# A change to a kernel

A Trainium2 kernel in raw Bass. Each change is traced through the code before it is run; then its result is given, and at the end why.

## The inputs

From the reference program:

~~~python
D_MODEL = 1024
BATCH = 1
SEQ = 1024
DEPTH = 1
DEC_BATCH = 8
DEC_SEQ = 4
PAST_LEN = 1024
PAGE_SIZE = 128
HEAD_DIM = 64
MIX_W = D_MODEL
ATT_W = MIX_W // 2
SB_HEADS = ATT_W // HEAD_DIM
SB_BIAS_INIT = -7.0
CONV_CH = MIX_W - ATT_W
CONV_WIDTH = 31
IN_W = 3 * ATT_W + 2 * CONV_CH
Q_BLOCK = 128
N_EXPERTS = 16
N_EXPERT_GROUPS = 4
EXPERTS_PER_GROUP = N_EXPERTS // N_EXPERT_GROUPS
TOP_K = 2
D_EXPERT = D_MODEL // 2
EPS = 1e-6
kernel_name = 'hymba_stickbreak_conformer_moe_step'
_drawn_inputs = setup_inputs
def setup_inputs(seed: int = 0) -> dict:
    key = jax.random.key(seed)
    ks = jax.random.split(key, 32)
    f32 = jnp.float32
    n_pages = PAST_LEN // PAGE_SIZE
    n_used = DEC_BATCH * n_pages
    n_pool = n_used + n_used // 4
    nrm = lambda k, shape, s: jax.random.normal(k, shape, f32) * s
    page_table = jax.random.permutation(ks[5], n_pool)[:n_used].reshape(DEC_BATCH, n_pages).astype(jnp.int32)
    return {
        'x_prompt': nrm(ks[0], (BATCH, SEQ, D_MODEL), 1.0),
        'x_sample': nrm(ks[1], (DEC_BATCH, DEC_SEQ, D_MODEL), 1.0),
        'cache_k': nrm(ks[2], (DEPTH, n_pool, PAGE_SIZE, SB_HEADS, HEAD_DIM), 1.0),
        'cache_v': nrm(ks[3], (DEPTH, n_pool, PAGE_SIZE, SB_HEADS, HEAD_DIM), 1.0),
        'state_conv': nrm(ks[4], (DEPTH, DEC_BATCH, CONV_WIDTH - 1, CONV_CH), 0.5),
        'page_table': page_table,
        'c_prompt': nrm(ks[6], (BATCH, D_MODEL), 1.0),
        'c_sample': nrm(ks[7], (DEC_BATCH, D_MODEL), 1.0),
        'w_ada': nrm(ks[8], (DEPTH, D_MODEL, 6 * D_MODEL), 0.5 * D_MODEL ** -0.5),
        'b_ada': nrm(ks[9], (DEPTH, 6 * D_MODEL), 0.02),
        'norm_mix': 1.0 + nrm(ks[10], (DEPTH, D_MODEL), 0.05),
        'norm_ffn': 1.0 + nrm(ks[11], (DEPTH, D_MODEL), 0.05),
        'w_in': nrm(ks[12], (DEPTH, D_MODEL, IN_W), D_MODEL ** -0.5),
        'q_norm': 1.0 + nrm(ks[13], (DEPTH, HEAD_DIM), 0.05),
        'k_norm': 1.0 + nrm(ks[14], (DEPTH, HEAD_DIM), 0.05),
        'sb_bias': SB_BIAS_INIT + nrm(ks[25], (DEPTH, SB_HEADS), 0.1),
        'conv_w': nrm(ks[15], (DEPTH, CONV_WIDTH, CONV_CH), CONV_WIDTH ** -0.5),
        'conv_b': nrm(ks[16], (DEPTH, CONV_CH), 0.02),
        'conv_ln_g': 1.0 + nrm(ks[17], (DEPTH, CONV_CH), 0.05),
        'conv_ln_b': nrm(ks[18], (DEPTH, CONV_CH), 0.02),
        'w_out': nrm(ks[19], (DEPTH, MIX_W, D_MODEL), MIX_W ** -0.5),
        'w_router': nrm(ks[20], (D_MODEL, N_EXPERTS), D_MODEL ** -0.5),
        'b_router': nrm(ks[21], (N_EXPERTS,), 0.01),
        'w_gate': nrm(ks[22], (DEPTH, N_EXPERTS, D_MODEL, D_EXPERT), D_MODEL ** -0.5),
        'w_up': nrm(ks[23], (DEPTH, N_EXPERTS, D_MODEL, D_EXPERT), D_MODEL ** -0.5),
        'w_down': nrm(ks[24], (DEPTH, N_EXPERTS, D_EXPERT, D_MODEL), D_EXPERT ** -0.5),
    }
def setup_inputs(seed=0):
    import zlib
    import numpy as np
    out = dict(_drawn_inputs(seed))
    spreads = {}
    factors = {'cache_k': 7.533,
     'cache_v': 5.912,
     'q_norm': 8.0,
     'sb_bias': 6.979,
     'conv_b': 5.156,
     'conv_ln_g': 4.128,
     'conv_ln_b': 8.0}
    for name, (base, spread) in spreads.items():
        noise = np.random.default_rng([zlib.crc32(name.encode()), seed]).standard_normal(out[name].shape)
        drawn = base * np.exp(spread * noise) if base else spread * noise
        out[name] = jnp.asarray(drawn.astype(out[name].dtype))
    for name, factor in factors.items():
        out[name] = (out[name] * factor).astype(out[name].dtype)
    return out
~~~

## The kernel

This version passes the check below. Parts that the changes do not touch are left out, as marked.

~~~python
from contextlib import ExitStack
import concourse.bass as bass
from concourse import mybir
F32 = mybir.dt.float32
BF16 = mybir.dt.bfloat16
I32 = mybir.dt.int32
ALU = mybir.AluOpType
ACT = mybir.ActivationFunctionType
AX_X = mybir.AxisListType.X
P = 128
EPS = 1e-6
NEG = -1.0e30
# ... lines 13 to 18 left out
    def wait(self, back=0):
# ... lines 20 to 25 left out
def decoder_step(nc, x_prompt, x_sample, cache_k, cache_v, state_conv, page_table, c_prompt, c_sample,
# ... lines 27 to 30 left out
    SEQ, D = x_prompt.shape[1:]
# ... lines 32 to 39 left out
    E, _, F = w_gate.shape[1:]
# ... lines 41 to 43 left out
    NTP = SEQ // P
    NT = NTP + 1
    TOK = SEQ + NS
    NPAIR = H // 2
# ... lines 48 to 50 left out
    UR = P // 2
# ... lines 52 to 63 left out
    qT_d = nc.dram_tensor("qT_d", [NPAIR, P, SEQ], F32).ap()
    kT_d = nc.dram_tensor("kT_d", [NPAIR, P, SEQ], F32).ap()
# ... lines 66 to 79 left out
    with ctx:
# ... lines 81 to 93 left out
        before = sb("before", [P, P], BF16)
# ... lines 95 to 151 left out
        bank = ctx.enter_context(nc.psum_tensor("bank", [P, 8, 512], F32))
# ... lines 153 to 176 left out
        GX = TAIL + SEQ
# ... lines 178 to 193 left out
        WIDE = (SEQ, SEQ // 2)
# ... lines 195 to 202 left out
        oT = big[:, O0:].rearrange("p (c n) -> p c n", c=NPAIR)
# ... lines 204 to 330 left out
        names = ("c_in const_in pool_const c_sig c_silu cT_ps cT_sb st_ps st_sb ada_used rows_done late_used "
# ... lines 332 to 334 left out
                 "qk_mm keep_done sig_done scan_done a_done at_ps at_sb pv_mm o_sb w_attn_in w_conv_in "
# ... lines 336 to 340 left out
        S = {n: sem(n) for n in names}
# ... lines 342 to 411 left out
        def stage_pair(eng, pair):
            s = pair % 2
            eng.dma_start(stage[:, s, 0, :], qT_d[pair]).then_inc(stage_in[s], 16)
            eng.dma_start(stage[:, s, 1, :], kT_d[pair]).then_inc(stage_in[s], 16)
            eng.dma_start(stage[:, s, 2, :].rearrange("p (b n) -> p b n", b=NTP),
                          vp_out[:, pair * P:(pair + 1) * P].rearrange("(b p) n -> p b n", p=P))\
                .then_inc(stage_in[s], 16)
        block = ctx.enter_context(nc.Block())
        QB_ORDER = [qb for i in range(NTP // 2) for qb in (NTP - 1 - i, i)]
        U = NPAIR * NTP
        CYCLES = U // 2
        assert NTP == 8 and NPG == 8 and DB == 8 and CYCLES == 2 * DB and KS == 2 * PAGE
        def unit(u):
            return u // NTP, QB_ORDER[u % NTP]
        def keys(u):
            return (QB_ORDER[u % NTP] + 1) * P
        SUB = [(u, b0, min(b0 + 4, QB_ORDER[u % NTP] + 1)) for u in range(U)
               for b0 in range(QB_ORDER[u % NTP] // 4 * 4, -1, -4)]
        assert all([SUB[3 * c + i][0] for i in range(3)] == [2 * c, 2 * c, 2 * c + 1] for c in range(CYCLES))
        def subs_before(u):
            return sum(k < u for k, _, _ in SUB)
        PAGES = {c: (list(range(8)) if c == 0 else list(range(4 * (c + 1), 4 * (c + 2))) if c + 1 < CYCLES else [])
                 for c in range(CYCLES)}
        ROUND = []
        for c in range(CYCLES):
# ... lines 437 to 442 left out
            if c == CYCLES - 2:
                ROUND += [("m", 0)]
        ROUND += [("a", 2 * (3 * CYCLES - 1) + h) for h in range(2)]
        TURN_BANK = {item: 4 + i % 2 for i, item in enumerate(ROUND)}
        @block.sync
        def _(sp):
# ... lines 449 to 534 left out
            def stage_first():
                n = SEQ - P
# ... lines 537 to 621 left out
            def store_h2(t):
# ... lines 623 to 625 left out
                else:
                    sp.dma_start(h2_d[SEQ:TOK, :].rearrange("b (j n) -> j b n", j=4), h2[t % 2][:, 0:AC])\
# ... lines 628 to 656 left out
            for t in range(NT):
                if t == NBT + 2:
                    sp.wait_ge(S["pv_mm"], U)
# ... lines 660 to 740 left out
        def _(pool):
# ... lines 742 to 810 left out
            y_smp = cvT[:, :, SEQ:TOK].rearrange("p c (b n) -> p c b n", b=DB)
# ... lines 812 to 839 left out
            pool.wait_ge(S["pv_mm"], U)
# ... lines 841 to 863 left out
            for s in range(NEB):
                pool.indirect_dma_start(out=xb[:, s, :], out_offset=None, in_=yp, in_offset=rows_at(eo_col[:, s:s + 1]),
                                        bounds_check=SEQ - 1, **FAR).then_inc(xb_in[s], EARLY)
# ... lines 867 to 876 left out
            def gather_out(t, s, cols, before=None):
# ... lines 878 to 886 left out
                pool.indirect_dma_start(out=xb[:, s, :], out_offset=None, in_=yp, in_offset=rows_at(o_col[:, s, 0:1]),
                                        bounds_check=SEQ - 1, **FAR).then_inc(xb_in[s], 16)
# ... lines 889 to 893 left out
            def scatter_prompt(s):
                pool.indirect_dma_start(out=yp, out_offset=rows_at(o_col[:, s, 0:1]), in_=xb[:, s, :], in_offset=None,
                                        bounds_check=SEQ - 1, **FAR).then_inc(out_st[s], 16)
# ... lines 897 to 901 left out
            for s in range(NEB):
                pool.wait_ge(S["e_done"], N0["e_done"] + s + 1)
                pool.indirect_dma_start(out=yp, out_offset=rows_at(eo_col[:, s:s + 1]), in_=ye[:, s, :], in_offset=None,
                                        bounds_check=SEQ - 1, **FAR).then_inc(out_st[s], EARLY)
# ... lines 906 to 940 left out
        def _(act):
# ... lines 942 to 945 left out
            nc.scalar.activation(cT[:, :, 0:1 + DB],
                                 bank[:, 0, 0:KD * 16].rearrange("p (k n) -> p k n", k=KD)[:, :, 0:1 + DB],
                                 ACT.Copy).then_inc(S["cT_sb"], 1)
            act.wait_ge(S["grow_ps"], N0["grow_ps"] + 1)
            nc.scalar.activation(grow, bank[:, 1, 0:AC], ACT.Copy).then_inc(S["grow_sb"], 1)
# ... lines 951 to 957 left out
            def norm_x(t):
                act.wait_ge(S["x_rstd"], t + 1)
                act.wait_ge(S["x_sq"], t + 1)
                nc.scalar.activation(hrow[:, t % 2, :], xt[:, t % 2, :], ACT.Copy,
# ... lines 962 to 975 left out
            def evac_taps():
                act.wait_ge(S["st_ps"], 1)
                nc.scalar.activation(cw[:, :, 0:CW + 3],
                                     bank[:, 7, 0:NCH * 64].rearrange("p (k n) -> p k n", k=NCH)[:, :, 0:CW + 3],
                                     ACT.Copy).then_inc(S["st_sb"], 1)
                nc.scalar.activation(nbb[:, :], bb[:, :], ACT.Copy, scale=-1.0)
                nc.scalar.activation(nbs[:, :], bs[:, :], ACT.Copy, scale=-1.0)
            def evac_state(j):
                act.wait_ge(S["st_ps"], j + 2)
                for ch in range(NCH):
                    nc.scalar.activation(
                        glu_s[:, ch, 4 * j:4 * j + 4, 0:TAIL],
                        bank[:, 7, ch * 120:(ch + 1) * 120].rearrange("p (b n) -> p b n", b=4),
                        ACT.Copy).then_inc(S["st_sb"], 1)
            def evac_post(t):
                if t < NTP:
                    act.wait_ge(S["post_ps"], 3 * t + 1)
                    nc.scalar.activation(glu_x[:, :, TAIL + t * P:TAIL + (t + 1) * P],
                                         bank[:, 7, :].rearrange("p (k n) -> p k n", k=NCH), ACT.Copy)\
                        .then_inc(S["glu_sb"], 1)
                    for j, (dst, done) in enumerate(((qT_t, "q_sb"), (kT_t, "k_sb"))):
# ... lines 997 to 999 left out
                        nc.scalar.activation(dst, bank[:, 5 + j, :], ACT.Copy).then_inc(S[done], 1)
                    if t == NTP - 1:
                        for w, own in ((0, qT_t), (1, kT_t), (2, v_t[:, t % 2, :])):
                            if w < 2:
                                act.wait_ge(S[("q_sb", "k_sb")[w]], NTP)
                            nc.scalar.activation(stage[:, 0, w, SEQ - P:SEQ], own[:, 0:P], ACT.Copy)\
                                .then_inc(S["own_staged"], 1)
                else:
                    act.wait_ge(S["post_ps"], 3 * t + 3)
                    nc.scalar.activation(glu_s[:, :, :, TAIL:],
                                         bank[:, 7, 0:P].rearrange("p (c b n) -> p c b n", c=NCH, b=DB),
                                         ACT.Copy).then_inc(S["glu_sb"], 1)
                    for j, (dst, done) in enumerate(((qTs, "q_sb"), (kTs, "k_sb"))):
                        nc.scalar.activation(dst[:, :, :],
                                             bank[:, 5 + j, 0:P].rearrange("p (k n) -> p k n", k=NPAIR),
                                             ACT.Copy).then_inc(S[done], 1)
# ... lines 1016 to 1022 left out
            for t in range(NTP):
# ... lines 1024 to 1035 left out
                    square_x(t + 2)
                act.wait_ge(S["mm_chunk"], NCHUNK * t + 4)
                if t >= 1:
                    act.wait_ge(S["qk_scaled"], t)
                nc.scalar.activation(sq_t, flat[:, 0:1024], ACT.Square).then_inc(S["qk_sq"], 1)
                if t == 1:
                    evac_state(0)
                act.wait_ge(S["mm_chunk"], NCHUNK * t + 5)
                if t >= 2:
                    act.wait_ge(kv_st[s], 32 * (t // 2))
                nc.scalar.activation(v_t[:, s, :], bank[:, 4 if t >= 1 else 2, :], ACT.Copy).then_inc(S["v_done"], 1)
                if t == 1:
                    evac_state(1)
                if t + 2 < NT:
                    norm_x(t + 2)
            s = NTP % 2
            act.wait_ge(S["mm_chunk"], MM_ALL)
            act.wait_ge(S["glu_done"], NTP - 1)
            nc.scalar.activation(sg_t[:, s, 0:P], bank[:, 3, P:2 * P], ACT.Sigmoid).then_inc(S["sg_done"], 1)
            act.wait_ge(S["qk_scaled"], NTP)
            nc.scalar.activation(sq_t[:, 0:2 * P], bank[:, 0, 0:2 * P], ACT.Square).then_inc(S["qk_sq"], 1)
            nc.scalar.activation(smp_v, bank[:, 0, 2 * P:3 * P], ACT.Copy).then_inc(S["v_done"], 1)
            evac_post(NTP - 1)
            evac_post(NT - 1)
            def sigmoids(i):
                keeps(i)
                sigs(i)
            def keeps(i):
                u, b0, b1 = SUB[i]
                K, w = keys(u), u % 2
                pair, _ = unit(u)
                first = WIDE[w] - K + b0 * P
                n = (b1 - b0) * P
                for h in range(2):
                    act.wait_ge(S["qk_mm"], 2 * i + h + 1)
                    if u >= 2:
                        moved = i % 3 == 0 and u % NTP == 0
                        act.wait_ge(S["a_done"], 2 * (i - 2 if moved else i - 3) + h + 1)
                    nc.scalar.activation(keep[w][h][:, first:first + n], bank[:, 2 * (i % 2) + h, 0:n],
                                         ACT.Sigmoid, scale=-(HD ** -0.5),
                                         bias=nbb[:, 2 * pair + h:2 * pair + h + 1]).then_inc(S["keep_done"], 1)
            def sigs(i):
                u, b0, b1 = SUB[i]
                w = u % 2
                pair, _ = unit(u)
                n = (b1 - b0) * P
                for h in range(2):
                    if u >= 2:
                        act.wait_ge(S["at_ps"], 2 * (i - 3) + h + 1)
                    nc.scalar.activation(sig[w][h][:, b0 * P:b1 * P], bank[:, 2 * (i % 2) + h, 0:n], ACT.Sigmoid,
                                         scale=HD ** -0.5, bias=bb[:, 2 * pair + h:2 * pair + h + 1])\
                        .then_inc(S["sig_done"], 1)
            def evac_aT(i):
                u, b0, b1 = SUB[i]
                if u >= 2:
                    act.wait_ge(S["pv_mm"], u - 1)
                for h in range(2):
                    act.wait_ge(S["at_ps"], 2 * i + h + 1)
                    nc.scalar.activation(aT[u % 2][h][:, b0 * P:b1 * P], bank[:, TURN_BANK["a", 2 * i + h], 0:(b1 - b0) * P],
                                         ACT.Copy).then_inc(S["at_sb"], 1)
            def evac_page(n):
                if n == 0:
                    act.wait_ge(kv_st[0], 32 * (NTP // 2))
                    act.wait_ge(kv_st[1], 32 * (NTP // 2) + 16)
                act.wait_ge(S["kt_ps"], 8 + n + 1)
                act.wait_ge(S["s_mm"], n // NPG)
                g = n % NPG
                nc.scalar.activation(kT[:, :, g * P:(g + 1) * P],
                                     bank[:, TURN_BANK["k", n], :].rearrange("p (c n) -> p c n", c=NPAIR),
                                     ACT.Copy).then_inc(S["kt_act"], 1)
            def sigmoids_s(b):
                act.wait_ge(S["s_mm"], b + 1)
                act.wait_ge(S["s_at"], b)
                act.wait_ge(S["s_a"], b)
                for dst, scale, bias, done in ((keep_s, -(HD ** -0.5), nbs, "s_keep"), (sig_s, HD ** -0.5, bs, "s_sig")):
                    nc.scalar.activation(dst[:, 0:KS], bank[:, 7, 0:KS], ACT.Sigmoid, scale=scale, bias=bias[:, :])\
                        .then_inc(S[done], 1)
                    nc.scalar.activation(dst[3 * NS:, KS:KS + DS], bank[3 * NS:, 7, KS:KS + DS], ACT.Sigmoid,
                                         scale=scale, bias=bias[3 * NS:, :]).then_inc(S[done], 1)
            def evac_o_all(b):
                act.wait_ge(S["s_pv"], b + 2)
                act.wait_ge(S["s_o_ps"], b)
                nc.scalar.activation(o_all, bank[:, 7, 0:P], ACT.Copy).then_inc(S["s_o_all"], 1)
# ... lines 1119 to 1125 stand in the diff
                if j >= 1:
                    act.wait_ge(S["ln_sum2"], N0["ln_sum2"] + j)
                nc.scalar.activation(ln_a[:, :, 0:n], cvT[:, :, c0:c0 + n], ACT.Square).then_inc(S["ln_sq"], 1)
            sigmoids(0)
            for c in range(CYCLES):
                if c in (1, 5, 9):
                    if c == 1:
                        act.wait_ge(S["qkT_st"], 32 * NTP)
                        act.wait_ge(kv_st[1], 32 * (NTP // 2) + 16)
                    else:
                        act.wait_ge(S["pv_mm"], 2 * c - 2)
                    stage_pair(act, (c + 3) // 4)
                keeps(3 * c + 1)
                if c >= 1:
                    evac_aT(3 * c - 1)
                sigs(3 * c + 1)
                if c >= 1:
                    evac_o(2 * c - 2)
                keeps(3 * c + 2)
                for n in PAGES[c][0:2]:
                    evac_page(n)
                sigs(3 * c + 2)
                evac_aT(3 * c)
                for n in PAGES[c][2:]:
                    evac_page(n)
                evac_aT(3 * c + 1)
                if c + 1 < CYCLES:
                    keeps(3 * c + 3)
                if c >= 1:
                    evac_o(2 * c - 1)
                if c + 1 < CYCLES:
                    sigs(3 * c + 3)
                else:
                    ln_square(0)
                if c % 2 == 0:
                    sigmoids_s(c // 2)
                else:
                    evac_o_all(c // 2)
            evac_aT(3 * CYCLES - 1)
            evac_o(U - 2)
            evac_o(U - 1)
            def ln_gate(j):
                c0, n = LN_COLS[j]
                act.wait_ge(S["ln_norm"], N0["ln_norm"] + j + 1)
                if j >= 1:
                    act.wait_ge(S["ln_done"], N0["ln_done"] + j)
                for ch in range(NCH):
                    nc.scalar.activation(ln_b[:, ch, 0:n], cvT[:, ch, c0:c0 + n], ACT.Sigmoid,
                                         scale=cw[:, ch, CW + 1:CW + 2], bias=cw[:, ch, CW + 2:CW + 3])\
                        .then_inc(S["ln_sig"], 1)
            def square(t):
                act.wait_ge(S["x1_done"], N0["x1_done"] + t + 1)
                if 1 <= t < NTP:
                    act.wait_ge(S["x2_var"], N0["x2_var"] + t)
                n, at, squares = (D, 4, sqx) if t < NTP else (AC, 5, ln_s[0])
                nc.scalar.activation(squares[:, 0:n], x1[:, t % 3, 0:n], ACT.Square, accum_out=st[:, at:at + 1])\
                    .then_inc(S["x2_sq"], 1)
            def strip_logits(t):
                n = P if t < NTP else NS
                act.wait_ge(S["lgT_ps"], N0["lgT_ps"] + t + 1)
                if t >= 2:
                    act.wait_ge(S["lg_mm"], t - 1)
                nc.scalar.activation(lgT[:, t % 2, 0:n], lg_strip[:, t % 2, 0:n], ACT.Copy).then_inc(S["lgT_sb"], 1)
            def evac_xe(s):
                act.wait_ge(S["e_xps"], N0["e_xps"] + s + 1)
                for j in range(2):
                    nc.scalar.activation(xeT[:, s, 4 * j:4 * j + 4, :],
                                         bank[:, XE_BANKS[s][j], :].rearrange("p (k n) -> p k n", k=4), ACT.Copy)\
                        .then_inc(S["e_xsb"], 1)
            def early_sigmoid(s):
                act.wait_ge(S["e_gu"], N0["e_gu"] + s + 1)
                nc.scalar.activation(acte[:, s, :], bank[:, EG_BANK[s], :], ACT.Sigmoid).then_inc(S["e_sig"], 1)
            def evac_acte(s):
                act.wait_ge(S["e_aps"], N0["e_aps"] + s + 1)
                nc.scalar.activation(acteT[:, s, :, :], bank[:, EA_BANK[s], :].rearrange("p (k n) -> p k n", k=KF), ACT.Copy)\
                    .then_inc(S["e_asb"], 1)
            ln_gate(0)
            for t in range(NT):
                if t < NTP - 1:
                    square(t)
                if t == NBT:
                    act.wait_ge(S["e_z"], N0["e_z"] + 1)
                    nc.scalar.activation(b_e, b_z, ACT.Exp).then_inc(S["e_exp"], 1)
                if t == NTP - 2:
                    square(NTP - 1)
                    evac_xe(0)
                act.wait_ge(S["h2_ps"], N0["h2_ps"] + t + 1)
                if t < NTP:
                    for j in range(2):
                        nc.scalar.activation(h2T[:, t % 2, 4 * j:4 * j + 4, :],
                                             bank[:, 4 + j, :].rearrange("p (k n) -> p k n", k=4), ACT.Copy)\
                            .then_inc(S["h2T_sb"], 1)
                else:
                    nc.scalar.activation(h2T[:, t % 2, 0:2, :], bank[:, 4, 0:2 * P].rearrange("p (k n) -> p k n", k=2),
                                         ACT.Copy).then_inc(S["h2T_sb"], 2)
                for j, at in LN_AT.items():
                    if t == at:
                        ln_square(j)
                    if t == at + 1:
                        ln_gate(j)
                if t == LN_AT[2] + 1:
                    nc.scalar.activation(st[:, 60:61], mhalf[:, 0:1], ACT.Exp)
                if t == NBT + 1:
                    act.wait_ge(S["e_hot"], N0["e_hot"] + 1)
                    nc.scalar.activation(b_at32, b_at, ACT.Copy).then_inc(S["e_hot32"], 1)
                if t == NTP - 2:
                    square(NTP)
                    evac_xe(1)
                if t < NTP - 1:
                    strip_logits(t)
            strip_logits(NT - 2)
            strip_logits(NT - 1)
            act.wait_ge(S["z_ready"], N0["z_ready"] + 1)
            nc.scalar.activation(r_e, r_z, ACT.Exp).then_inc(S["exp_ready"], 1)
            for s in range(NEB):
                early_sigmoid(s)
            evac_acte(0)
            act.wait_ge(S["hot_ready"], N0["hot_ready"] + 1)
            nc.scalar.activation(at_row32, at_row, ACT.Copy).then_inc(S["row32_ready"], 1)
            act.wait_ge(S["eq_ready"], 1)
            nc.scalar.activation(tile_id[:, :, 0, :], tile_id[:, :, 2, :], ACT.Copy, scale=part[:, 0:1])\
                .then_inc(S["part_ready"], 1)
            evac_acte(1)
            def turned_lo(s):
                nc.scalar.activation(xgT[:, s, 0:4, :],
                                     bank[:, 4, :].rearrange("p (k n) -> p k n", k=4), ACT.Copy)\
# ... lines 1252 to 1260 left out
            def turned_act(t, d):
                act.wait_ge(S["aT_ps"], t + 1)
                act.wait_ge(S["y_mm"], 2 * t + 2)
                nc.scalar.activation(actT[:, d, :, :], bank[:, 4, :].rearrange("p (k n) -> p k n", k=KF), ACT.Copy)\
# ... lines 1265 to 1277 left out
            for hf in range(2):
                act.wait_ge(S["aT_ps"], last + 1 + hf)
                nc.scalar.activation(actT[:, 1, 2 * hf:2 * hf + 2, :],
                                     bank[:, 4 + hf, 2 * P * hf:2 * P * (hf + 1)].rearrange("p (k n) -> p k n", k=2), ACT.Copy)\
                    .then_inc(S["aT_sb"], 1)
        @block.tensor
        def _(pe):
# ... lines 1285 to 1418 left out
                        mm.then_inc(S["mm_chunk"], 1)
                if k == KD - 2:
                    turn_h(1)
            for t in range(1, NTP):
                s = t % 2
                pe.wait_ge(S["hT_sb"], 2 * t + 2)
                for n, (cc, freed) in enumerate(zip(CHUNKS, ("glu_done", "glu_done", "qk_scaled", "qk_scaled",
                                                             "v_done"))):
                    pe.wait_ge(S[freed], t)
                    if cc < 2:
                        pe.wait_ge(S["qk_sq"], t)
                    if cc == 4:
                        pe.wait_ge(S["sg_done"], t)
                        pe.wait_ge(S["v_done"], t)
                    if cc == 2:
                        pe.wait_ge(S["sg_done"], t + 1)
                    for k in range(KD):
                        mm = pe.matmul(bank[:, 4 if cc == 2 else cc, :], hT[:, s, k, :], w_in_sb[:, k, cc * 512:(cc + 1) * 512],
                                       start=(k == 0), stop=(k == KD - 1))
                    mm.then_inc(S["mm_chunk"], 1)
                    if t == 1 and n == 0:
                        turn_taps()
                    if n == 1:
                        turn_post(t - 1)
                    if n == 2:
                        turn_h(t + 1)
                    if t == 1 and n >= 3:
                        turn_state(n - 3)
                    for m in late_chunks(t, n):
                        ada_late(m)
            sample_chunks()
            turn_post(NTP - 1)
            turn_post(NTP)
            pe.wait_ge(S["qk_var"], NT)
            pe.wait_ge(S["late_rows"], NADA - 2)
            pe.wait_ge(S["mm_chunk"], MM_ALL)
            pe.sem_inc(S["kt_ps"], 8)
            pe.sem_inc(S["s_pv"], 1)
            def scores(i):
                u, b0, b1 = SUB[i]
                pair, qb = unit(u)
                s, n = pair % 2, (b1 - b0) * P
                if u % NTP == 0 and b1 > qb:
                    pe.wait_ge(stage_in[s], 48 * (pair // 2 + 1))
                if u == 0:
                    pe.wait_ge(S["own_staged"], N0["own_staged"] + 3)
                if i >= 2:
                    pe.wait_ge(S["sig_done"], 2 * (i - 1))
                own = b1 > qb
                for h in range(2):
                    mm = pe.matmul(bank[:, 2 * (i % 2) + h, 0:n], stage[64 * h:64 * h + 64, s, 0, qb * P:(qb + 1) * P],
                                   stage[64 * h:64 * h + 64, s, 1, b0 * P:b1 * P], start=True, stop=not own)
                    if not own:
                        mm.then_inc(S["qk_mm"], 1)
                if own:
                    for h in range(2):
                        pe.matmul(bank[:, 2 * (i % 2) + h, n - P:n], identb[:, :], causal[:, :],
                                  start=False, stop=True).then_inc(S["qk_mm"], 1)
            def turn_bank_free(item):
                at = ROUND.index(item)
                if at >= 2:
                    kind, n = ROUND[at - 2]
                    if kind == "a":
                        pe.wait_ge(S["at_sb"], n + 1)
                    elif kind == "k":
                        pe.wait_ge(S["kt_act"], n + 1)
                    else:
                        pe.wait_ge(S["ln_cent"], N0["ln_cent"] + 1)
                else:
                    pe.wait_ge(S["q_sb"], NT)
            def turn_a(i):
                u, b0, b1 = SUB[i]
                for h in range(2):
                    pe.wait_ge(S["a_done"], 2 * i + h + 1)
                    turn_bank_free(("a", 2 * i + h))
                    for kb in range(b0, b1):
                        mm = pe.transpose(bank[:, TURN_BANK["a", 2 * i + h], (kb - b0) * P:(kb - b0 + 1) * P],
                                          sig[u % 2][h][:, kb * P:(kb + 1) * P], identf[:, :])
                    mm.then_inc(S["at_ps"], 1)
            def values(u):
# ... lines 1499 to 1509 stand in the diff
            def turn_page(n):
                b, g = n // NPG, n % NPG
                pe.wait_ge(k_in[g], K0 + 16 * (b + 1))
                turn_bank_free(("k", n))
                for p in range(NPAIR):
                    mm = pe.transpose(bank[:, TURN_BANK["k", n], p * P:(p + 1) * P], k_pg[g][:, p * P:(p + 1) * P],
                                      identf[:, :])
                mm.then_inc(S["kt_ps"], 1)
            def scores_s(b):
                pe.wait_ge(S["kt_act"], NPG * (b + 1))
                if b == 0:
                    pe.wait_ge(S["qbd_done"], 1)
                    pe.wait_ge(S["glu_sb"], NT)
                else:
                    pe.wait_ge(S["s_o"], 2 * b)
                for p in range(NPAIR):
                    for j in range(4):
                        pe.matmul(bank[NS * j:NS * (j + 1), 7, 0:KS], q_bd[:, b, p, :], kT[:, p, j * KS:(j + 1) * KS],
                                  start=(p == 0), stop=(p == NPAIR - 1))
                for p in range(NPAIR):
                    pe.matmul(bank[3 * NS:, 7, KS:KS + DS], q_bd[:, b, p, :], kTs[:, p, b * DS:(b + 1) * DS],
                              start=(p == 0), stop=False)
                pe.matmul(bank[3 * NS:, 7, KS:KS + DS], q_of_row[:, :, :].rearrange("p h i -> p (h i)"),
                          causal[0:DS, 0:DS], start=False, stop=True).then_inc(S["s_mm"], 1)
            def turn_a_s(b):
                pe.wait_ge(S["s_a"], b + 1)
                for i in range(2):
                    pe.transpose(bank[:, 7, i * P:(i + 1) * P], sig_s[:, i * P:(i + 1) * P], identf[:, :])
                pe.transpose(bank[0:DS, 7, 2 * P:3 * P], sig_s[:, KS:KS + DS], identf[:, :]).then_inc(S["s_at"], 1)
            def values_s(b):
                pe.wait_ge(S["v_in"], 16 * (NPG + 1) * (b + 1))
                pe.wait_ge(S["s_at_sb"], 2 * (b + 1))
                for g in range(NPG):
                    i, j = g % 2, g // 2
                    for p in range(NPAIR):
                        pe.matmul(bank[NS * p:NS * (p + 1), 7, 0:P], aT_s[:, i * P + NS * j:i * P + NS * (j + 1)],
                                  v_pg[:, g, p * P:(p + 1) * P], start=(g == 0), stop=False)
                for p in range(NPAIR):
                    mm = pe.matmul(bank[NS * p:NS * (p + 1), 7, 0:P], aT_s[0:DS, 2 * P + 3 * NS:3 * P],
                                   v_new[:, p * P:(p + 1) * P], start=False, stop=True)
                mm.then_inc(S["s_pv"], 1)
            def strips_to_o(b):
                pe.wait_ge(S["s_o_all"], b + 1)
                pe.matmul(bank[:, 7, 0:NS], o_all, own_rows[:, :], start=True, stop=True).then_inc(S["s_o_ps"], 1)
            def ln_mean(j, out_bank):
                n = LN_COLS[j][1]
                pe.wait_ge(S["ln_sum"], N0["ln_sum"] + LN_SUMMED[j])
                if j >= 1:
                    pe.wait_ge(S["ln_norm"], N0["ln_norm"] + j)
                pe.matmul(bank[:, out_bank, 0:n], mean_of[:, :], ln_s[j][:, 0:n], start=True, stop=True)\
                    .then_inc(S["ln_mean"], 1)
            pe.wait_ge(S["qk_scaled"], NT)
            pe.wait_ge(S["v_done"], NT)
            scores(0)
            turn_sample_qk()
            for c in range(CYCLES):
                u, b = 2 * c, c // 2
                scores(3 * c + 1)
# ... lines 1568 to 1573 stand in the diff
                elif c >= 2:
                    strips_to_o(b - 1)
                for n in PAGES[c][0:2]:
                    turn_page(n)
# ... lines 1578 to 1585 stand in the diff
                if c % 2 == 0:
                    scores_s(b)
                else:
                    values_s(b)
                if c == CYCLES - 2:
                    turn_bank_free(("m", 0))
                    ln_mean(0, TURN_BANK["m", 0])
            turn_a(3 * CYCLES - 1)
            values(U - 2)
            strips_to_o(DB - 1)
            values(U - 1)
            MIX_AT = {t: max(u for u in range(U) if unit(u)[1] == t) + 1 for t in range(NTP)}
            def mix(t, part, halves=(0, 1), ks=(0, NPAIR)):
                if part == 0:
                    pe.wait_ge(S["o_sb"], MIX_AT[t])
                    if t >= 2:
                        pe.wait_ge(S["x1_tmp"], N0["x1_tmp"] + t - 1)
                    if t == 0:
                        pe.wait_ge(S["sig_done"], 2 * len(SUB))
                        pe.wait_ge(S["w_attn_in"], 16 + 16 * NPAIR)
                else:
                    pe.wait_ge(S["ln_done"], N0["ln_done"] + t // 4 + 1)
                    if t == 0:
                        pe.wait_ge(S["w_conv_in"], 16 + 16 * NPAIR)
                cat = oT if part == 0 else cvT
                for cc in halves:
                    for k in range(part * NPAIR + ks[0], part * NPAIR + ks[1]):
                        mm = pe.matmul(bank[:, 2 * (t % 2) + cc, :], cat[:, k % NPAIR, t * P:(t + 1) * P],
                                       w_out_sb[:, k, cc * 512:(cc + 1) * 512], start=(k == 0), stop=(k == KD - 1))
                if part == 1 and halves[-1] == 1:
                    mm.then_inc(S["mix_mm"], 1)
            def mix_sample():
                pe.wait_ge(S["x1_tmp"], N0["x1_tmp"] + NTP - 1)
                pe.wait_ge(S["s_o"], 2 * DB)
                pe.wait_ge(S["ln_done"], N0["ln_done"] + 3)
                for k in range(KD):
                    cat = oT if k < NPAIR else cvT
                    for j in range(4):
                        mm = pe.matmul(bank[NS * j:NS * (j + 1), 0, 0:AC], cat[:, k % NPAIR, SEQ:TOK],
                                       w_out_sb[:, k, AC * j:AC * (j + 1)], start=(k == 0), stop=(k == KD - 1))
                mm.then_inc(S["mix_mm"], 1)
            def row_sum():
                pe.wait_ge(S["x2_sq"], N0["x2_sq"] + NT)
                pe.wait_ge(S["e_xsb"], N0["e_xsb"] + 2)
                pe.matmul(bank[:, 1, 0:1], strip_sum[:, :], st[:, 5:6], start=True, stop=True).then_inc(S["row_sum"], 1)
            def ln_var(j):
                pe.wait_ge(S["ln_sum2"], N0["ln_sum2"] + j + 1)
                if j == 0:
                    pe.wait_ge(S["s_o"], 2 * DB)
                for i, (c0, n) in enumerate(LN_BLOCKS[j]):
                    mm = pe.matmul(bank[0:n, 7, i:i + 1], ln_s[j][:, c0:c0 + n], mean_of[:, 0:1], start=True, stop=True)
                mm.then_inc(S["ln_var"], 1)
            def ln_spread(j):
                n = LN_BLOCKS[j][0][1]
                pe.wait_ge(S["ln_diag"], N0["ln_diag"] + LN_DIAGS[j])
                pe.matmul(bank[:, 7, 0:LN_COLS[j][1]], mean_of[0:n, :], ln_d[0:n, 0:LN_COLS[j][1]], start=True, stop=True)\
                    .then_inc(S["ln_bc"], 1)
            def route(t):
                pe.wait_ge(S["h2_done"], N0["h2_done"] + t + 1)
                if t >= 1:
                    pe.wait_ge(S["h2T_sb"], 2 * t)
                for k in range(KD if t < NTP else 2):
                    mm = pe.transpose(bank[:, 4 + k // 4, (k % 4) * P:(k % 4 + 1) * P], h2[t % 2][:, k * P:(k + 1) * P],
                                      identf[:, :])
                mm.then_inc(S["h2_ps"], 1)
            def router_strips(t):
                pe.wait_ge(S["h2T_sb"], 2 * t + 2)
                for i in range(KD // 4):
                    for j in range(4):
                        k = KD // 4 * j + i
                        n, turned = (P, h2T[:, t % 2, k, :]) if t < NTP else \
                            (NS, h2T[:, t % 2, k % 2, NS * (k // 2):NS * (k // 2 + 1)])
                        mm = pe.matmul(lg_strip[NS * j:NS * j + E, t % 2, 0:n], wr[:, k, :], turned,
                                       start=(i == 0), stop=(i == KD // 4 - 1))
                mm.then_inc(S["lgT_ps"], 1)
            def router_sum(t):
                n = P if t < NTP else NS
                pe.wait_ge(S["lgT_sb"], N0["lgT_sb"] + t + 1)
                pe.matmul(bank[0:n, 6, t * E:(t + 1) * E], lgT[:, t % 2, 0:n], strip_sum[:, 0:E], start=True, stop=True)\
                    .then_inc(S["lg_mm"], 1)
            def early_ranks():
                pe.wait_ge(S["e_mask"], N0["e_mask"] + 1)
                pe.wait_ge(S["ln_norm"], N0["ln_norm"] + 3)
                ranks = bank[:, 7, 0:(NBT + 1) * E]
                pe.matmul(ranks, before[:, :], b_maskb, start=True, stop=False)
                for t in range(NBT):
                    mm = pe.matmul(ranks[:, (t + 1) * E:].rearrange("p (t e) -> p t e", e=E), onesb[:, :],
                                   b_maskb[:, t * E:(t + 1) * E].unsqueeze(1).broadcast_to([P, NBT - t, E]),
                                   start=False, stop=(t == NBT - 1))
                mm.then_inc(S["e_rank"], 1)
            def early_slots():
                pe.wait_ge(S["e_hot"], N0["e_hot"] + 1)
                for t in range(NBT):
                    pe.matmul(bank[:, 7, 128:128 + 2 * NEB].rearrange("p (w n) -> p w n", w=2), b_at[:, t, :], b_id[:, t, :, :],
# ... lines 1680 to 1781 left out
            def to_slots(out, rows, cols, split):
                for a in range(2 * NT):
                    n = cols(a).shape[-1]
                    for half, c0, c1 in ((slice(0, UR), 0, split), (slice(UR, P), split, n)):
                        mm = pe.matmul(out[half, :, 0:c1 - c0], rows[:, a, :], cols(a)[:, :, c0:c1],
# ... lines 1787 to 1805 left out
            def gate_or_up(s, w, k0, k1, held=None):
                w_sb = (wg_sb, wu_sb)[w]
                held = held or (w_sb[:, 0, :, :], w_sb[:, 1, :, :])
                for k in range(k0, k1):
                    for x in range(2):
                        half = slice(UR * x, UR * (x + 1))
                        mm = pe.matmul(bank[half, 2 * s + w, :], xgT[:, s, k, half], held[x][:, k, :],
# ... lines 1813 to 1818 left out
            def down(s, w):
                for k in range(KF):
                    for x in range(2):
                        half = slice(UR * x, UR * (x + 1))
                        mm = pe.matmul(bank[half, 6 + w, :], actT[:, s, k, half], wd_sb[:, x, k, w * 512:(w + 1) * 512],
# ... lines 1824 to 1876 left out
            def last_up(hf, k0, k1):
                f = slice(F // 2 * hf, F // 2 * (hf + 1))
                for k in range(k0, k1):
                    for x in range(2):
                        half = slice(UR * x, UR * (x + 1))
                        mm = pe.matmul(bank[half, LAST_UP[hf], f], xgT[:, 1, k, half], wu_sb[:, x, k, f],
# ... lines 1883 to 1889 left out
            def last_down(hf, w):
                for k in (2 * hf, 2 * hf + 1):
                    for x in range(2):
                        half = slice(UR * x, UR * (x + 1))
                        mm = pe.matmul(bank[half, 6 + w, :], actT[:, 1, k, half], wd_sb[:, x, k, w * 512:(w + 1) * 512],
# ... lines 1895 to 1913 left out
        def _(dve):
# ... lines 1915 to 1946 left out
            def early_rows(hf):
                half = slice(P * hf, P * hf + P)
                dve.wait_ge(S["ada_used"], 2 * KD * (hf + 1))
                dve.wait_ge(S["grow_sb"], N0["grow_sb"] + 1)
                c.put(V.tensor_copy(mrow[:, 0, half], bank[:, 5 * hf, 0:P]))
                V.scalar_tensor_tensor(mrow[:, 1, half], bank[:, 5 * hf, P:2 * P], 1.0, grow[:, half], ALU.add, ALU.mult)\
# ... lines 1953 to 1960 left out
            def conv_taps(pair, chs, t0, t1):
                n0 = pair * 2 * P
                if t0 == 0:
                    dve.wait_ge(S["glu_sb"], 2 * pair + 2)
# ... lines 1965 to 2098 left out
            def evac_o_s(b):
                dve.wait_ge(S["s_o_ps"], b + 1)
                own = bank[:, 7, 0:NPAIR * 2 * DS].rearrange("p (c n) -> p c n", c=NPAIR)
                for hh in range(2):
                    pp = slice(64 * hh, 64 * hh + 64)
                    V.tensor_copy(oT[pp, :, SEQ + b * DS:SEQ + (b + 1) * DS], own[pp, :, DS * hh:DS * hh + DS])\
                        .then_inc(S["s_o"], 1)
            def conv_tap(tap):
                n0 = SEQ - 2 * P
                for ch in range(NCH):
                    out, x = cvT[:, ch, n0:SEQ], glu_x[:, ch, n0 + tap:SEQ + tap]
# ... lines 2110 to 2125 left out
            TAPS_BY = [max(cy, min(2 * cy - 4, CYCLES + cy - 6)) for cy in range(CYCLES + 1)]
            assert TAPS_BY[-1] == CW - 5
            for cy in range(CYCLES):
# ... lines 2129 to 2141 left out
                if cy == CYCLES - 1:
# ... lines 2143 to 2148 left out
                if cy == CYCLES - 2:
# ... lines 2150 to 2362 left out
            def early_combine(s):
# ... lines 2364 to 2366 left out
                for h in range(2):
                    half = slice(512 * h, 512 * (h + 1))
                    c.put(V.tensor_tensor(ye[:, s, half], bank[:, EY_BANK[s] + h, :], gate_row[:, 0, half], ALU.mult))
# ... lines 2370 to 2496 left out
            def experts_of(n, held):
                ends = r_cmp[:, 0:2 * n * E].rearrange("p (x t e) -> p x t e", x=2, e=E)
                for x, unit in ((0, r_au), (1, r_bu)):
                    m = min(n, unit.shape[1])
                    c.wait(back=2)
                    c.put(V.tensor_tensor(ends[:, x, 0:m], row(r_end, m, E),
                                          unit[:, 0:m].unsqueeze(2).broadcast_to([P, m, E]), ALU.is_le))
# ... lines 2504 to 2573 left out
            for half, n in ((slice(0, UR), MT), (slice(UR, P), MB)):
                c.put(V.tensor_copy(r_tok[half, 0:n], bank[half, 2, 0:n]))
            for half, n in ((slice(0, UR), MT), (slice(UR, P), MB)):
                c.wait(back=1)
                c.put(V.scalar_tensor_tensor(r_tok[half, 0:n], bank[half, 2, MT:MT + n], float(P), r_tok[half, 0:n],
# ... lines 2579 to 2582 left out
            c.put(V.tensor_scalar(r_smp, r_tok, float(SEQ + P), None, ALU.is_ge))
# ... lines 2584 to 2586 left out
            c.put(V.tensor_scalar(r_t2, r_tok, float(SEQ + P), FAR_ROW, ALU.is_lt, ALU.mult))
            c.put(V.scalar_tensor_tensor(r_far, r_tok, -float(P), r_far, ALU.add, ALU.add))
            c.wait(back=1)
            c.put(V.scalar_tensor_tensor(r_t2, r_tok, -float(SEQ + P), r_t2, ALU.add, ALU.add))
# ... lines 2591 to 2617 left out
            def combine(t, d, nth):
                dve.wait_ge(S["y_mm"], 2 * t + 6)
                dve.wait_ge(grow_in[d], 16 * nth)
                for h in range(2):
                    half = slice(512 * h, 512 * (h + 1))
                    c.put(V.tensor_tensor(y_t[:, d, half], bank[:, 6 + h, :], gate_row[:, d, half], ALU.mult))
# ... lines 2624 to 2654 left out
            for h in range(2):
                half = slice(512 * h, 512 * (h + 1))
                dve.wait_ge(S["y_mm"], 2 * last + 5 + h)
                settle(dve)
                c.put(V.tensor_tensor(y_t[:, 1, half], bank[:, 6 + h, :], gate_row[:, 1, half], ALU.mult))
                c.wait()
                V.tensor_tensor(xb[:, 1, half], y_t[:, 1, half], xb[:, 1, half], ALU.add).then_inc(S["y_done"], 1)
# ... lines 2662 to 2688 left out
~~~

## The check

Each version is built for the chip and then run in the instruction-level simulator with its race detector on. The run must end, and the outputs must be finite and agree with the reference within bounds. A version can fail by a data race, a semaphore race, a deadlock, NaN or inf, wrong values, a read of memory that it has not written, or a refusal by the build. The simulator fills memory that was never written with NaN and refuses most reads of bytes that still belong to an earlier tile.

## Change 1, to the kernel above

~~~diff
--- before.py
+++ after.py
@@ -1119,7 +1119,8 @@
             def evac_o(u):
                 pair, qb = unit(u)
                 act.wait_ge(S["pv_mm"], u + 1)
-                nc.scalar.activation(oT[:, pair, qb * P:(qb + 1) * P], bank[:, 6, 0:P], ACT.Copy).then_inc(S["o_sb"], 1)
+                nc.scalar.activation(oT[:, pair, qb * P:(qb + 1) * P], bank[:, 6, u % 2 * P:(u % 2 + 1) * P], ACT.Copy)\
+                    .then_inc(S["o_sb"], 1)
             def ln_square(j):
                 c0, n = LN_COLS[j]
                 act.wait_ge(S["ln_cent"], N0["ln_cent"] + j + 1)
@@ -1499,11 +1500,11 @@
                 pair, qb = unit(u)
                 s = pair % 2
                 pe.wait_ge(S["at_sb"], 2 * subs_before(u + 1))
-                if u >= 1:
-                    pe.wait_ge(S["o_sb"], u)
+                if u >= 2:
+                    pe.wait_ge(S["o_sb"], u - 1)
                 for kb in range(qb + 1):
                     for h in range(2):
-                        mm = pe.matmul(bank[64 * h:64 * h + 64, 6, 0:P],
+                        mm = pe.matmul(bank[64 * h:64 * h + 64, 6, u % 2 * P:(u % 2 + 1) * P],
                                        stage[:, s, 2, kb * P + 64 * h:kb * P + 64 * h + 64],
                                        aT[u % 2][h][:, kb * P:(kb + 1) * P], start=(kb == 0), stop=(kb == qb))
                 mm.then_inc(S["pv_mm"], 1)
@@ -1568,6 +1569,7 @@
                 if c >= 1:
                     turn_a(3 * c - 1)
                     values(u - 2)
+                    values(u - 1)
                 scores(3 * c + 2)
                 if c % 2 == 1:
                     turn_a_s(b)
@@ -1578,8 +1580,6 @@
                 if c + 1 < CYCLES:
                     scores(3 * c + 3)
                 turn_a(3 * c)
-                if c >= 1:
-                    values(u - 1)
                 for n in PAGES[c][2:]:
                     turn_page(n)
                 turn_a(3 * c + 1)
~~~

### Trace

1. Hunks in order.
 - `evac_o(u)` (ScalarE) now reads `bank[:, 6, u % 2 * P:(u % 2 + 1) * P]` instead of columns 0:128.
 - `values(u)` (TensorE) writes that same half. Its wait changes from `o_sb >= u` for u >= 1 to `o_sb >= u - 1` for u >= 2.
 - In the PE cycle, `values(u - 1)` now follows `values(u - 2)` directly, before `scores(3c+2)`.
 - The old call after `turn_a(3c)` goes.

2. Shapes and operands. Even units use columns 0:128 and odd units 128:256, which are bytes 0:512 and 512:1024 of bank 6. One matmul output stays inside one 2 KiB bank. The writes start at partitions 0 and 64, and the ScalarE copy reads fp32 over 128 partitions. All of this is legal.

3. Does the earlier `values(u - 1)` have its operands? It waits `at_sb >= 2 * subs_before(2c) = 6c`. At c=1 that is 6, covering subs 0, 1 and 2. PE issues `turn_a(2)` just before, and ScalarE issues `evac_aT(2)` after `keeps(4)`, whose scores PE issued first. At c=15 the value is 90, from `evac_aT(44)`. The wait is reachable without `scores(3c+2)`, so no cycle arises here.

4. Can the `o_sb` waits stick? At c=1, `values(0)` and `values(1)` have no such wait. At c=2, `values(2)` needs 1 and `values(3)` needs 2; ScalarE issues `evac_o(0)` and `evac_o(1)` in its cycle 1. At c=8, `values(14)` needs 13 and `values(15)` needs 14, supplied by `evac_o(12)` and `evac_o(13)` in cycle 7. At the tail `values(31)` needs 30, given by `evac_o(29)` in cycle 15. No deadlock.

5. Are the other users of `pv_mm` hurt? It still counts units in order. `evac_aT` for u waits `pv_mm >= u - 1`, so `aT[u % 2]` has been consumed by unit u-2. `stage_pair` at c=5 waits 8, meaning units 0 to 7 are done, so pair 0's stage slot is free. Finishing `values(u - 1)` earlier only relaxes these.

6. Does `start=True` in one half damage the other? It clears has_written bits over the whole bank for the written quadrants, and not the data. `values(u-2)` has issued its last matmul before `values(u-1)` issues its first, and matmuls complete in program order. No group is still open, so the sums are right.

7. Is the data of a half reused too early? `values(u)` overwrites the half of u-2, and `o_sb >= u - 1` means `evac_o(u-2)` has completed. By bytes this is closed.

8. Is it closed by bank? Take c=1. PE finishes `values(0)`, and `pv_mm` becomes 1. ScalarE, after `sigs(4)`, executes `evac_o(0)`: it waits `pv_mm >= 1` and reads bank 6, columns 0:128, all partitions. PE goes on to `values(1)`, whose only wait is `at_sb >= 6`, met by `evac_aT(2)`, which ScalarE issued before `evac_o(0)`. `values(1)` writes bank 6, columns 128:256, on partitions 0:63 and 64:127. Neither wait mentions the other access. The old `o_sb >= 1` ordered them and is gone.

9. Middle trip, c=8: `evac_o(14)` waits `pv_mm >= 15`, while `values(15)` waits `o_sb >= 14` and `at_sb >= 48`. `evac_o(14)` would make `o_sb` 15, which is not required. QB_ORDER gives unit 15 qb=3, so eight matmuls follow. Could `sigs(25)` push the read safely past them? That would be timing only, with no semaphore behind it. `evac_o(14)` waits for no `pv_mm` of 16.

10. Tail: `values(30)`, then `strips_to_o(7)`, then `values(31)`, which needs only `o_sb >= 30`. `evac_o(30)` waits `pv_mm >= 31`. Again the pair is unordered on bank 6.

11. The Trainium skill's PSUM page states that a TensorE write and a ScalarE read in one bank and quadrant at once raise PSUM_COLLISION, even at disjoint columns, and that guarding must be by bank and quadrant. Both halves share bank 6 and all four quadrants, so the column split does not separate them.

12. Forecast: waits are satisfiable, sums and byte reuse are sound. The one fault is the unordered PE write of one half of bank 6 against the ScalarE read of the other, first at `values(1)` against `evac_o(0)`, repeated every cycle. A PSUM bank conflict is expected first; the remaining doubt is whether the detector tracks whole banks or only overlapping bytes.

Verdict before the run: it fails with a data race (chance of passing: 22 in 100).

### Result

The version failed with a data race.

~~~text
PsumBankConflict: PSUM bank conflict (core 0): PE WRITE(bank) and the earlier Activation READ(bank) both use PSUM bank 6, partitions 0-31, and nothing orders them: the earlier instruction is Activation instruction #195 and engine PE is only synchronized with Activation instructions through #192.
Prior Instruction I-2469 : ACT Activation wait:S[pv_mm]>=1 out=[dt.float32@big_set+21248:[[24576, 128], [1, 128]]] in=[dt.float32@bank_set+3072:[[4096, 128], [1, 128]], 0, 1, 0] func=ActivationFunctionType.Copy  update:S[o_sb]++1
Current Instruction I-4870 :  PE Matmult wait:S[at_sb]>=6 out=[dt.float32@bank_set+3200:[[4096, 64], [1, 128]]] in=[dt.float32@big_set+14344:[[24576, 128], [1, 128]], dt.float32@big_set+2048:[[24576, 128], [1, 64]]] start_tensor_calc=True stop_tensor_calc=True tile_size=(128, 64) tile_position=(0, 0) 
~~~

## Trying a fix

Step 8 found this fault. Activation I-2469 (pv_mm>=1) is evac_o(0) reading bank 6; PE I-4870 (at_sb>=6) is values(1). Step 11's bank rule needs both units' writes before either read, and both reads before the next pair.

~~~diff
--- before.py
+++ after.py
@@ -1119,5 +1119,5 @@
             def evac_o(u):
                 pair, qb = unit(u)
-                act.wait_ge(S["pv_mm"], u + 1)
+                act.wait_ge(S["pv_mm"], u // 2 * 2 + 2)
                 nc.scalar.activation(oT[:, pair, qb * P:(qb + 1) * P], bank[:, 6, u % 2 * P:(u % 2 + 1) * P], ACT.Copy)\
                     .then_inc(S["o_sb"], 1)
@@ -1502,5 +1502,5 @@
                 pe.wait_ge(S["at_sb"], 2 * subs_before(u + 1))
                 if u >= 2:
-                    pe.wait_ge(S["o_sb"], u - 1)
+                    pe.wait_ge(S["o_sb"], u // 2 * 2)
                 for kb in range(qb + 1):
                     for h in range(2):
~~~

Both reads of a pair now follow both writes, and the next pair's writes follow both reads. The two halves and back-to-back calls stay. The new risk is a deadlock: evac_o(2c-2) waits for values(2c-1), which needs at_sb 6c from the earlier evac_aT(3c-1), so no cycle appears. At the tail evac_o(30) waits 32 while values(31) needs o_sb 30. A hidden reader in left-out lines is the remaining doubt. Chance of passing: 90 in 100.

The patched version passed the check.

The run confirms that the new counts order both accesses and cause no deadlock; the patched version was not run on a chip. It cures the fault and keeps both halves and the neighbouring `values` calls, but gives up `evac_o(u)` for even u beside `values(u + 1)`. "needs both units' writes before either read" is false: restoring `o_sb >= u` for u >= 1 in `values(u)` would also order the bank, alternating write and read.

## Why change 1 failed

A PSUM bank is guarded by bank and quadrant, not by address; this comes from the message and from the Trainium skill's PSUM page. In the kernel before the change, `o_sb >= u` put each write after the previous unit's read. That page measures a TensorE write against a ScalarE read at disjoint columns as a collision with wrong read data, so a chip is at risk when the two overlap in time (not run).

The trace in hindsight. The forecast was right. Step 8 decided it, with the same pair and the same two waits that the message prints; step 11 supplied the bank and quadrant rule. Step 10 is too short in one point: `values(31)` also waits for `at_sb >= 96`, but `evac_aT(47)` meets that before `evac_o(30)`, so the pair stays unordered as it says. The result settles the doubt left in step 12: the detector tracks whole banks, since it objected to disjoint columns. The run stopped at the first pair, so it did not show those of steps 9 and 10. The patched version has neither: `evac_o(14)` waits for `pv_mm` 16 and `evac_o(30)` for 32, and an even unit from 2 on waits for `o_sb >= u`.

To carry over. When one PSUM buffer is split into two halves for double buffering, check whether both halves lie in one bank and quadrant; if so, a wait that protects only the reused half does not by itself order the write of one half against another engine's read of the other.
